# A change to a kernel

A Trainium2 kernel in Tile. Each change is traced through the code before it is run; then its result is given, and at the end why.

## The inputs

From the reference program:

~~~python
D_MODEL = 1024
BATCH = 1
SEQ = 512
DEPTH = 1
DEC_BATCH = 8
DEC_SEQ = 4
PAST_LEN = 4096
PAGE_SIZE = 128
LRU_WIDTH = D_MODEL // 2
LRU_HEADS = 8
LRU_HEAD_DIM = LRU_WIDTH // LRU_HEADS
LRU_CONV = 4
LRU_C = 8.0
SC_WIDTH = D_MODEL // 2
SC_CONV = 3
SSM_WIDTH = D_MODEL // 2
SSM_GROUP = 16
SSM_GROUPS = SSM_WIDTH // SSM_GROUP
SSM_STATE = 64
N_BRANCH = 3
D_FF = 4 * D_MODEL
N_IN = 2 * LRU_WIDTH + 3 * SC_WIDTH + SSM_WIDTH + N_BRANCH * D_MODEL
SPLITS = [LRU_WIDTH, 2 * LRU_WIDTH, 2 * LRU_WIDTH + SC_WIDTH, 2 * LRU_WIDTH + 2 * SC_WIDTH,
          2 * LRU_WIDTH + 3 * SC_WIDTH, 2 * LRU_WIDTH + 3 * SC_WIDTH + SSM_WIDTH]
ALPHA = (2 * DEPTH) ** 0.25
BETA = (8 * DEPTH) ** -0.25
LN_EPS = 1e-5
kernel_name = "hybrid_rglru_shortconv_s5_step"
F32 = jnp.float32
_first_inputs = setup_inputs
_narrow_inputs = setup_inputs
~~~

The reference program's inputs, by name, type and shape:

~~~text
x_prompt: float32 [1, 512, 1024]
x_sample: float32 [8, 4, 1024]
state_lru_conv: float32 [1, 8, 3, 512]
state_lru_h: float32 [1, 8, 512]
state_sconv: float32 [1, 8, 2, 512]
state_ssm_re: float32 [1, 8, 32, 64]
state_ssm_im: float32 [1, 8, 32, 64]
w_in: float32 [1, 1024, 6144]
conv_a_w: float32 [1, 4, 512]
conv_a_b: float32 [1, 512]
gate_x_w: float32 [1, 8, 64, 64]
gate_x_b: float32 [1, 512]
gate_a_w: float32 [1, 8, 64, 64]
gate_a_b: float32 [1, 512]
lru_lambda: float32 [1, 512]
conv_b_w: float32 [1, 3, 512]
ssm_a_re: float32 [1, 32, 64]
ssm_a_im: float32 [1, 32, 64]
ssm_log_dt: float32 [1, 32, 64]
ssm_b_re: float32 [1, 32, 64, 16]
ssm_b_im: float32 [1, 32, 64, 16]
ssm_c_re: float32 [1, 32, 16, 64]
ssm_c_im: float32 [1, 32, 16, 64]
ssm_d: float32 [1, 512]
glu_w: float32 [1, 512, 512]
glu_b: float32 [1, 512]
proj_a: float32 [1, 512, 1024]
proj_b: float32 [1, 512, 1024]
proj_c: float32 [1, 512, 1024]
w_out: float32 [1, 1024, 1024]
ln1_g: float32 [1, 1024]
ln1_b: float32 [1, 1024]
mlp_up: float32 [1, 1024, 4096]
mlp_down: float32 [1, 4096, 1024]
ln2_g: float32 [1, 1024]
ln2_b: float32 [1, 1024]
~~~

## The kernel

This version passes the check below. Parts that the changes do not touch are left out, as marked.

~~~python
import math
from contextlib import ExitStack
import numpy as np
import concourse.bass as bass
import concourse.tile as tile
from concourse import mybir
from concourse._compat import with_exitstack
from concourse.masks import make_identity
F32 = mybir.dt.float32
F32R = mybir.dt.float32r
I32 = mybir.dt.int32
AF = mybir.ActivationFunctionType
ALU = mybir.AluOpType
MUL, ADD, SUB = ALU.mult, ALU.add, ALU.subtract
D = 1024
NB, NS = 8, 4
TS = NB * NS
TP = 512
T = TS + TP
H2 = T // 2
HA = TS + TP // 2
HB = TP // 2
KT = D // 128
NCH = T // 4
ALPHA = 2.0 ** 0.25
EPS = 1e-5
MAGIC = 12582912.0
DFF = 4096
NG = DFF // 512
RAHEAD = 2
W2 = 1
AH1 = 4
CP = {}
# ... lines 34 to 39 left out
NCP = _o
ST = {"lc": 0, "lh": 108, "sc": 144, "sr": 216, "si": 360}
NST = 504
def z_blocks():
    us = [20, 21, 22, 23]
    xy = [b for c in range(4) for b in (c, 4 + c)]
    sb = [8, 9, 10, 11]
    cs = [b for c in range(4) for b in (12 + c, 16 + c)]
    return us, xy, sb, cs
@with_exitstack
def kernel_body(ctx: ExitStack, tc: tile.TileContext, I, O):
    nc = tc.nc
    V, S, G, PE = nc.vector, nc.scalar, nc.gpsimd, nc.tensor
    const = ctx.enter_context(tc.tile_pool(name="const", bufs=1))
    slot = ctx.enter_context(tc.tile_pool(name="slot", bufs=14))
    rawp = ctx.enter_context(tc.tile_pool(name="rawp", bufs=3))
    wp = ctx.enter_context(tc.tile_pool(name="wp", bufs=4))
    tp_ = ctx.enter_context(tc.tile_pool(name="tmp", bufs=4))
    small = ctx.enter_context(tc.tile_pool(name="small", bufs=6))
    psb = ctx.enter_context(tc.tile_pool(name="psb", bufs=4, space=bass.MemoryType.PSUM))
    ph1 = ExitStack()
    s1 = ph1.enter_context(tc.tile_pool(name="s1", bufs=1))
    s2 = ph1.enter_context(tc.tile_pool(name="s2", bufs=2))
    def stile(dt=F32, shape=(128, 4, T), name="s"):
        return slot.tile(list(shape), dt, tag="s", name=name)
    def ttile(n=T, name="t"):
        return tp_.tile([128, n], F32, tag="t", name=name)
    def big():
        return psb.tile([128, 2, 512], F32, tag="big", name="big")
    def flat(ps):
        return ps[:, :, 0:H2]
    def two(ap):
        return ap.rearrange("p (h n) -> p h n", h=2)
    NSUB = I["w"].shape[0]
    wst = {"raw": 0, "sub": 0, "r": {}, "hl": {}, "wp2": None, "cnt": -1, "ahead": 2}
    def w_load(i):
        r = rawp.tile([128, 1024], F32, tag="raw", name="raw")
        nc.sync.dma_start(out=r, in_=I["w"][i])
        wst["r"][i] = r
    def w_raw(i):
        while wst["raw"] <= min(i + RAHEAD, NSUB - 1):
            w_load(wst["raw"])
            wst["raw"] += 1
    def w_split(i):
        w_raw(i)
        r = wst["r"].pop(i)
        pool = wp
        if wst["wp2"] is not None:
            wst["cnt"] += 1
            if wst["cnt"] % (4 + W2) >= 4:
                pool = wst["wp2"]
        h = pool.tile([128, 1024], F32R, tag="wh", name="wh")
        l = pool.tile([128, 1024], F32R, tag="wl", name="wl")
        S.copy(h, r)
        V.tensor_tensor(l, r, h.bitcast(F32), op=SUB)
        wst["hl"][i] = (h, l)
    def wget(i, ahead=None):
        ahead = wst["ahead"] if ahead is None else ahead
        while wst["sub"] <= min(i + ahead, NSUB - 1):
            w_split(wst["sub"])
            wst["sub"] += 1
        return wst["hl"].pop(i)
    cur = [0]
    def wnext(ahead=None):
        r = wget(cur[0], ahead)
        cur[0] += 1
        return r
    def mm3(pairs, first, last, wh, wl, xh, xl):
        for oi, (w, x) in enumerate(((wh, xh), (wh, xl), (wl, xh))):
            for out, a, b in pairs:
                PE.matmul(out, w, x[:, a:b], start=first and oi == 0, stop=last and oi == 2)
    HALVES = ((0, H2), (H2, T))
    PHALVES = ((0, HA), (HA, T))
    def outs_flat(ps):
        return [(ps[:, h, 0:H2], h * H2, (h + 1) * H2) for h in range(2)]
    def outs_p(ps):
        return [(ps[:, 0, 0:HA], 0, HA), (ps[:, 1, TS:HA], HA, T)]
    warm = const.tile([128, 1], F32, name="warm")
    V.memset(warm, 0.0)
    S.activation(warm, warm, AF.Tanh)
    xr = [stile(name="xraw") for _ in range(2)]
    xh = [stile(F32R, name="xh") for _ in range(2)]
    xl = [stile(F32R, name="xl") for _ in range(2)]
    cp = const.tile([128, NCP], F32, name="cp")
    gw = const.tile([128, 2, 4, 128], F32, name="gw")
    def C(n, a=0, b=None):
        o, w = CP[n]
        return cp[:, o + a:o + (w if b is None else b)]
    st = const.tile([128, NST], F32, name="st")
    st_lc = st[:, 0:108].rearrange("p (c b k) -> p c b k", c=4, b=9)
# ... lines 130 to 133 left out
    UW = 384
    wu = {}
    for q in range(4):
        r = rawp.tile([128, 1024], F32, tag="raw", name="raw")
        if q == 0:
            for e in range(2):
                nc.sync.dma_start(out=xr[0][:, e], in_=I["xT"][:, e])
                nc.sync.dma_start(out=r[:, e * UW:(e + 1) * UW], in_=I["w"][q, :, e * UW:(e + 1) * UW])
        else:
            nc.sync.dma_start(out=xr[q // 2][:, 2 * (q % 2):2 * (q % 2) + 2], in_=I["xT"][:, 2 * q:2 * q + 2])
            nc.sync.dma_start(out=r[:, 0:2 * UW], in_=I["w"][q, :, 0:2 * UW])
        h = wp.tile([128, 1024], F32R, tag="wh", name="wh")
        l = wp.tile([128, 1024], F32R, tag="wl", name="wl")
        for e in range(2):
            k = 2 * q + e
            xv, xhv, xlv = (t[k // 4][:, k % 4] for t in (xr, xh, xl))
            ws = slice(e * UW, (e + 1) * UW)
            S.copy(xhv, xv)
            V.tensor_copy(h[:, ws], r[:, ws])
            V.tensor_tensor(l[:, ws], r[:, ws], h[:, ws].bitcast(F32), op=SUB)
            V.tensor_tensor(xlv, xv, xhv.bitcast(F32), op=SUB)
        wu[q] = (h, l)
    wst["raw"] = wst["sub"] = cur[0] = 4
    nc.sync.dma_start(out=cp, in_=I["cp"])
    nc.sync.dma_start(out=gw, in_=I["gw"])
    ident = const.tile([128, 128], F32, name="ident")
    make_identity(nc, ident)
    def X(k):
        return xh[k // 4][:, k % 4], xl[k // 4][:, k % 4]
    U = stile(shape=(128, 16, NCH), name="U")
    us_t = stile(shape=(128, 4, 4, NCH), name="us_t")
    def us_evac(ct, ps):
        for h in range(2):
            src = ps[:, h, 0:H2].rearrange("p (n s) -> p s n", s=4)
            dst = us_t[:, ct, :, h * (NCH // 2):(h + 1) * (NCH // 2)]
            (S.copy if h else V.tensor_copy)(dst, src)
    ups = [big() for _ in range(3)]
    for q in range(4):
        h, l = wu[q]
        for k2 in range(2):
            k = 2 * q + k2
            a, b = X(k)
            for ct in range(3):
                sl = slice(k2 * UW + ct * 128, k2 * UW + ct * 128 + 128)
                mm3(outs_flat(ups[ct]), k == 0, k == KT - 1, h[:, sl], l[:, sl], a, b)
    for ct in range(3):
        us_evac(ct, ups[ct])
    def tt(e, o, a, b, op):
        e.tensor_tensor(o, a, b, op=op)
    def ts(e, o, a, s0, s1_, op0, op1=None):
        if op1 is None:
            e.tensor_scalar(o, a, s0, None, op0=op0)
        else:
            e.tensor_scalar(o, a, s0, s1_, op0=op0, op1=op1)
    def ptile(n, name, dt=F32):
        return const.tile([128, n], dt, name=name)
    scr = {"o": 0}
    def stemp(n):
        o = scr["o"]
        scr["o"] += n
        return scr["t"][:, o:o + n]
    def precise_exp(dst, v, n, name):
        k = stemp(n)
        r = stemp(n)
        ii = ptile(n, name + "i", I32)
        ts(V, r, v, -87.0, 88.0, ALU.max, ALU.min)
        ts(V, k, r, 1.4426950408889634, MAGIC, MUL, ADD)
        ts(V, k, k, MAGIC, None, SUB)
        V.scalar_tensor_tensor(r, k, -0.693359375, r, op0=MUL, op1=ADD)
        V.scalar_tensor_tensor(r, k, 2.12194440e-4, r, op0=MUL, op1=ADD)
        cs = [1.0 / math.factorial(i) for i in range(8)]
        ts(V, dst, r, cs[7], cs[6], MUL, ADD)
        for c in cs[5::-1]:
            tt(V, dst, dst, r, MUL)
            ts(V, dst, dst, c, None, ADD)
        ts(V, ii, k, 127.0, 8388608.0, ADD, MUL)
        tt(V, dst, dst, ii.bitcast(F32), MUL)
    P = {}
    def params():
        scr["t"] = stile(shape=(128, 2176), name="scr")
        ev = stemp(20)
        ex = stemp(20)
        V.tensor_copy(ev[:, 0:16], C("ldt"))
        V.scalar_tensor_tensor(ev[:, 16:20], C("lam"), -1.0, C("lam"), op0=MUL, op1=ALU.min)
        precise_exp(ex, ev, 20, "e0")
        step, e = ex[:, 0:16], ex[:, 16:20]
# ... lines 220 to 232 left out
        V.scalar_tensor_tensor(sp, sp, 2.0, sq, op0=MUL, op1=ADD)
# ... lines 234 to 251 left out
        ts(V, kk, angf, 2.0 / math.pi, MAGIC, MUL, ADD)
        ts(V, kk, kk, MAGIC, None, SUB)
        c1 = float(np.float32(int(math.pi / 2 * 2048) / 2048.0))
        c2_ = math.pi / 2 - c1
# ... lines 256 to 261 left out
        sn = const.tile([128, 8, 16], F32, name="sn")
        cn = const.tile([128, 8, 16], F32, name="cn")
# ... lines 264 to 292 left out
        A_r = const.tile([128, 16, 4], F32, name="A_r")
        A_i = const.tile([128, 16, 4], F32, name="A_i")
        F_r = const.tile([128, 16, 4], F32, name="F_r")
        F_i = const.tile([128, 16, 4], F32, name="F_i")
        u1, u2 = stemp(16), stemp(16)
        def cmul(orr, oi, ar, ai, br, bi):
            tt(V, u1, ar, br, MUL)
            tt(V, u2, ai, bi, MUL)
            tt(V, orr, u1, u2, SUB)
            tt(V, u1, ar, bi, MUL)
            tt(V, u2, ai, br, MUL)
            tt(V, oi, u1, u2, ADD)
# ... lines 305 to 351 left out
    Y = stile(shape=(128, 16, NCH), name="Y")
    zc = stile(shape=(128, 4, 4, NCH), name="zc")
    SU = {}
    ssr = const.tile([128, 16, NB], F32, name="ssr")
    ssi = const.tile([128, 16, NB], F32, name="ssi")
    def ssm_pre(u):
        j0 = 2 * u
        bc = s1.tile([128, 2, 4, 32], F32, tag="bc", name="bc", bufs=2)
        nc.sync.dma_start(out=bc, in_=I["bc"][:, j0:j0 + 2])
        wt = s1.tile([128, 2, 2, 4, 32], F32, tag="wt", name="wt")
        oo = s2.tile([128, 2, 2, 4, 32], F32, tag="oo", name="oo")
        t1 = s1.tile([128, 2, 4, 32], F32, tag="xc", name="sp1")
        t2 = s1.tile([128, 2, 4, 32], F32, tag="xd", name="sp2")
        nci = s2.tile([128, 2, 32], F32, tag="nci", name="nci")
        sh = [128, 2, 4, 32]
        def cb(x):
            return x[:, j0:j0 + 2].unsqueeze(3).to_broadcast(sh)
        def bb(i):
            return bc[:, :, i].unsqueeze(2).to_broadcast(sh)
# ... lines 371 to 386 left out
    def ssm_a(u):
        q = SU[u]
        wt, bc, nci = q["wt"], q["bc"], q["nci"]
        pb = big()
# ... lines 391 to 395 left out
        W = s1.tile([128, 2, 2, 128], F32, tag="W", name="W")
# ... lines 397 to 401 left out
        M = s1.tile([128, 2, 128], F32, tag="M", name="M")
# ... lines 403 to 414 left out
    def ssm_b(u):
        q = SU[u]
        W = q["W"]
        j0 = 2 * u
        sps = []
        pb = big()
# ... lines 421 to 427 left out
        sr, si = sps[0][:, :, NB:], sps[1][:, :, NB:]
        er, ei = P["E_r"][:, j0:j0 + 2], P["E_i"][:, j0:j0 + 2]
        X_ = s1.tile([128, 2, 2, 128], F32, tag="X", name="X")
        a = s1.tile([128, 2, 128], F32, tag="xa", name="xa")
        b = s1.tile([128, 2, 128], F32, tag="xb", name="xb")
        c = s1.tile([128, 2, 128], F32, tag="xc", name="xc")
        d = s1.tile([128, 2, 128], F32, tag="xd", name="xd")
# ... lines 435 to 444 left out
        HP = s2.tile([128, 2, 2, 137], F32, tag="HP", name="HP")
# ... lines 446 to 457 left out
    def ssm_c(u):
        q = SU.pop(u)
        M, oo, HP = q["M"], q["oo"], q["HP"]
        b = big()
        y = b[:, 0, 0:2 * NCH].rearrange("p (j n) -> p j n", j=2)
        for j in range(2):
            PE.matmul(y[:, j], M[:, j], U[:, 2 * u + j], start=True, stop=False)
            PE.matmul(y[:, j], oo[:, 0, j].rearrange("p s c -> p (s c)"), HP[:, 0, j, 0:NCH], start=False, stop=False)
            PE.matmul(y[:, j], oo[:, 1, j].rearrange("p s c -> p (s c)"), HP[:, 1, j, 0:NCH], start=False, stop=True)
        S.activation(Y[:, 2 * u:2 * u + 2], y, AF.Gelu_apprx_tanh)
    def z_move(jj):
        for s in range(4):
            nc.sync.dma_start(out=zc[32 * jj:32 * jj + 32, :, s], in_=Y[32 * s:32 * s + 32, jj:16:4])
    def ssm_state():
# ... lines 472 to 475 left out
        a = s1.tile([128, 16, NB], F32, tag="xa", name="fa")
        b = s1.tile([128, 16, NB], F32, tag="xb", name="fb")
# ... lines 478 to 485 left out
    def z_tile(outs):
        h, l = wnext()
        for k in range(KT):
            a, b = X(k)
            sl = slice(k * 128, k * 128 + 128)
            mm3(outs, k == 0, k == KT - 1, h[:, sl], l[:, sl], a, b)
    ps = big()
# ... lines 493 to 495 left out
    def u_move(jj):
        for sx in range(4):
            nc.sync.dma_start(out=U[32 * sx:32 * sx + 32, jj:16:4], in_=us_t[32 * jj:32 * jj + 32, :, sx])
    SL, SH_, SSC = C("slc"), C("slh"), C("ssc")
# ... lines 500 to 503 left out
    def a_conv(ct, ps):
# ... lines 505 to 512 left out
        def w(k):
            return C("caw", 4 * k + ct, 4 * k + ct + 1)
        acc = ttile(568, "cacc")
        V.tensor_scalar(acc, xp[:, 0:568], w(0), C("cab", ct, ct + 1), op0=MUL, op1=ADD)
        for k in (1, 2):
            V.scalar_tensor_tensor(acc, xp[:, k:568 + k], w(k), acc, op0=MUL, op1=ADD)
        xc = ttile(T, "xc")
        V.scalar_tensor_tensor(xc[:, 0:TS].rearrange("p (b s) -> p b s", b=NB), xs[:, :, 3:7], w(3),
                               acc[:, 0:56].rearrange("p (b k) -> p b k", b=NB)[:, :, 0:4], op0=MUL, op1=ADD)
        V.scalar_tensor_tensor(xc[:, TS:T], xp[:, 59:571], w(3), acc[:, 56:568], op0=MUL, op1=ADD)
        xcs[ct] = xc
    def a_gate(ct):
        xc = xcs.pop(ct)
        hb, c2 = P["hb"], P["c2"]
        tx = ttile(T, "tx")
        for g in range(2):
            ps = big()
            for o, a, b in outs_flat(ps):
                PE.matmul(o, gw[:, g, ct], xc[:, a:b], start=True, stop=True)
            if g == 0:
                S.activation(two(tx), flat(ps), AF.Tanh, bias=hb[:, ct:ct + 1], scale=0.5)
                V.scalar_tensor_tensor(bx[:, ct], tx, 1.0, xc, op0=ADD, op1=MUL)
            else:
                ta = ttile(T, "ta")
                S.activation(two(ta), flat(ps), AF.Tanh, bias=hb[:, 4 + ct:5 + ct], scale=0.5)
                S.activation(aT[:, ct], ta, AF.Tanh, bias=c2[:, ct:ct + 1], scale=c2[:, ct:ct + 1])
    AQ = {}
    def a_sqrt():
        AQ["q"] = stile(name="q")
        S.activation(AQ["q"], aT, AF.Sqrt, scale=-1.0)
    def a_coef(ct):
        r = ttile(T, "r")
        ts(G, r, aT[:, ct], -1.0, 1.0, MUL, ADD)
        V.reciprocal(r, r)
        ts(G, aT[:, ct], r, 2.0, -1.0, MUL, ADD)
        tt(V, r, r, AQ["q"][:, ct], MUL)
        tt(V, bx[:, ct], bx[:, ct], r, MUL)
    def a_scan():
        tm = s1.tile([128, 4, NB], F32, tag="tm", name="tm")
        prev = C("slh").rearrange("p (c b) -> p c b", c=4)
        for s in range(4):
            tt(V, tm, aT[:, :, s:TS:4], prev, MUL)
            prev = bx[:, :, s:TS:4]
            tt(V, prev, tm, prev, ADD)
        S.copy(st_lh[:, :, 0:NB], prev)
        for ct in range(4):
            V.tensor_tensor_scan(bx[:, ct, TS:T], aT[:, ct, TS:T], bx[:, ct, TS:T], 0.0, op0=MUL, op1=ADD)
        S.copy(st_lh[:, :, NB:NB + 1], bx[:, :, T - 1:T])
        AQ["ah"], AQ["al"] = stile(F32R, name="ah"), stile(F32R, name="al")
    def a_out(ct):
        ah, al = AQ["ah"], AQ["al"]
        tt(V, gy[:, ct], gy[:, ct], bx[:, ct], MUL)
        S.copy(ah[:, ct], gy[:, ct])
        tt(V, al[:, ct], gy[:, ct], ah[:, ct].bitcast(F32), SUB)
    side = {}
    def at(i, f, *a):
        side.setdefault(i, []).append((f, a))
    def run_side(i):
        for f, a in side.pop(i, []):
            f(*a)
    U0 = 13
# ... lines 574 to 590 left out
    for ct in range(4):
        ps = big()
        z_tile(outs_p(ps))
        a_conv(ct, ps)
        run_side(ti)
        ti += 1
        ps = big()
        z_tile(outs_flat(ps))
        S.activation(two(gy[:, ct]), flat(ps), AF.Gelu_apprx_tanh)
        run_side(ti)
        ti += 1
    sbt = stile(name="sbt")
    for ct in range(4):
        ps = big()
        z_tile(outs_flat(ps))
        S.copy(two(sbt[:, ct]), flat(ps))
        run_side(ti)
        ti += 1
    bh, bl = stile(F32R, name="bh"), stile(F32R, name="bl")
    for ct in range(4):
        ps = big()
        z_tile(outs_p(ps))
        sc = ttile(T, "sc")
        S.copy(sc[:, 0:TS], ps[:, 0, 0:TS])
        S.copy(two(sc[:, TS:T]), ps[:, :, TS:HA])
        run_side(ti)
        ti += 1
        ps = big()
        z_tile(outs_p(ps))
        up = ttile(562, "up")
        us_ = up[:, 0:48].rearrange("p (b k) -> p b k", b=NB)
        V.tensor_copy(us_[:, :, 0:2], SSC[:, 16 * ct:16 * ct + 16].rearrange("p (b k) -> p b k", b=NB))
        V.memset(up[:, 48:50], 0.0)
        tt(V, us_[:, :, 2:6], ps[:, 0, 0:TS].rearrange("p (b s) -> p b s", b=NB),
           sc[:, 0:TS].rearrange("p (b s) -> p b s", b=NB), MUL)
        tt(V, two(up[:, 50:562]), ps[:, :, TS:HA], two(sc[:, TS:T]), MUL)
        S.copy(st_sc[:, ct, 0:NB], us_[:, :, 4:6])
        S.copy(st_sc[:, ct, NB], up[:, 560:562])
        def w(k):
            return C("cbw", 4 * k + ct, 4 * k + ct + 1)
        acc = ttile(560, "bacc")
        V.tensor_scalar(acc, up[:, 0:560], w(0), None, op0=MUL)
        V.scalar_tensor_tensor(acc, up[:, 1:561], w(1), acc, op0=MUL, op1=ADD)
        vv = ttile(T, "vv")
        V.scalar_tensor_tensor(vv[:, 0:TS].rearrange("p (b s) -> p b s", b=NB), us_[:, :, 2:6], w(2),
                               acc[:, 0:48].rearrange("p (b k) -> p b k", b=NB)[:, :, 0:4], op0=MUL, op1=ADD)
        V.scalar_tensor_tensor(vv[:, TS:T], up[:, 50:562], w(2), acc[:, 48:560], op0=MUL, op1=ADD)
        tt(V, vv, vv, sbt[:, ct], MUL)
        S.copy(bh[:, ct], vv)
        tt(V, bl[:, ct], vv, bh[:, ct].bitcast(F32), SUB)
        run_side(ti)
        ti += 1
    m = [stile(name="m") for _ in range(2)]
    def k4(ps_outs, W, c, kh, kl):
        h, l = W
        for k in range(4):
            sl = slice(k * 256 + c * 128, k * 256 + c * 128 + 128)
            mm3(ps_outs, k == 0, k == 3, h[:, sl], l[:, sl], kh[:, k], kl[:, k])
    def merge(kh, kl, first, out=None):
        nonlocal ti
        W = None
        for mt in range(8):
            g = big()
            z_tile(outs_flat(g))
            if mt % 2 == 0:
                W = wnext()
            p = big()
            k4(outs_flat(p), W, mt % 2, kh, kl)
            th = ttile(T, "th")
            S.activation(two(th), flat(g), AF.Tanh, scale=0.5)
            dst = m[mt // 4][:, mt % 4]
            if first:
                V.scalar_tensor_tensor(two(dst), two(th), 1.0, flat(p), op0=ADD, op1=MUL)
            else:
                V.scalar_tensor_tensor(two(th), two(th), 1.0, flat(p), op0=ADD, op1=MUL)
                tt(G if out is None else V, dst, dst, th, ADD)
            if out is not None:
                hd, ld = (t[mt // 4][:, mt % 4] for t in out)
                S.mul(hd, dst, 0.5)
                V.scalar_tensor_tensor(ld, dst, 0.5, hd.bitcast(F32), op0=MUL, op1=SUB)
            run_side(ti)
            ti += 1
    merge(bh, bl, True)
    merge(AQ["ah"], AQ["al"], False)
    for i in sorted(side):
        run_side(i)
    ph1.close()
    wst["wp2"] = ctx.enter_context(tc.tile_pool(name="wp2", bufs=W2))
    wst["ahead"] = 2 + W2
    zf = zc.rearrange("p c s n -> p c (s n)")
    zh, zl = stile(F32R, name="zh"), stile(F32R, name="zl")
    for ct in range(4):
        S.copy(zh[:, ct], zf[:, ct])
        tt(V, zl[:, ct], zf[:, ct], zh[:, ct].bitcast(F32), SUB)
    ch, cl = stile(F32R, name="ch"), stile(F32R, name="cl")
    W = None
    for ct in range(4):
        if ct % 2 == 0:
            W = wnext()
        ps = big()
        k4(outs_flat(ps), W, ct % 2, zh, zl)
        th = ttile(T, "th")
        S.activation(two(th), flat(ps), AF.Tanh, bias=P["hb"][:, 8 + ct:9 + ct], scale=0.5)
        V.scalar_tensor_tensor(th, th, 1.0, zf[:, ct], op0=ADD, op1=MUL)
        tv = th.rearrange("p (s n) -> p n s", s=4)
        cv, dv = (t[:, ct].rearrange("p (n s) -> p n s", s=4) for t in (ch, cl))
        S.mul(cv, tv, 0.5)
        V.scalar_tensor_tensor(dv, tv, 0.5, cv.bitcast(F32), op0=MUL, op1=SUB)
    mh = [stile(F32R, name="mh") for _ in range(2)]
    ml = [stile(F32R, name="ml") for _ in range(2)]
    merge(ch, cl, False, (mh, ml))
    nc.sync.dma_start(out=O["st"], in_=st)
    x1 = [stile(name="x1") for _ in range(2)]
    for a in range(2):
        nc.sync.dma_start(out=x1[a][:, :, 0:HA], in_=I["xT"][:, 4 * a:4 * a + 4, 0:HA])
    xtok = stile(shape=(128, 2, 1024), name="xtok")
    nc.sync.dma_start(out=xtok, in_=I["xB"].rearrange("(t p) d -> p t d", t=2))
    x1h = [stile(F32R, name="x1h") for _ in range(2)]
    x1l = [stile(F32R, name="x1l") for _ in range(2)]
    def pair_ap(t, mp, a, b):
        return t[mp // 2][:, 2 * (mp % 2):2 * (mp % 2) + 2, a:b]
    TOK = ((0, 32), (32, 160), (160, 288), (288, 416), (416, 544))
    L = {}
    epst = const.tile([128, 1], F32, name="epst")
    V.memset(epst, EPS)
    l1g = const.tile([128, 8], F32, name="l1g")
    ts(V, l1g, C("l1g"), -0.5, None, MUL)
    def ln_T(t):
        c0, c1 = TOK[t]
        n = c1 - c0
        tp = big()
        for ft in range(8):
            o = 128 * (ft % 4)
            PE.transpose(tp[0:n, ft // 4, o:o + 128], x1[ft // 4][:, ft % 4, c0:c1], ident)
        bs = small.tile([128, 2, 6], F32, tag="bs", name="bs")
        for h in range(2):
            V.bn_stats(bs[0:n, h], tp[0:n, h])
        L[t] = [n, tp, bs]
    def ln_rstd(n, bs):
        mv = small.tile([128, 2], F32, tag="mv", name="mv")
        V.bn_aggr(mv[0:n], bs[0:n])
        rs = small.tile([128, 4], F32, tag="rs", name="rs")
        v, y, q, nm = (rs[0:n, i:i + 1] for i in range(4))
        mu = mv[0:n, 0:1]
        S.activation(y, mv[0:n, 1:2], AF.Sqrt, bias=epst[0:n])
        ts(V, v, mv[0:n, 1:2], EPS, None, ADD)
        V.reciprocal(y, y)
        V.scalar_tensor_tensor(q, y, v, y, op0=MUL, op1=MUL)
        V.scalar_tensor_tensor(y, q, 3.0, y, op0=SUB, op1=MUL)
        return mu, y, nm
    def ln1_N(t):
        n, tp, bs = L[t]
        mu, y, nm = ln_rstd(n, bs)
        V.scalar_tensor_tensor(nm, mu, -1.0, y, op0=MUL, op1=MUL)
        xn = stile(shape=(128, 2, 512), name="xn")
        S.activation(xn[0:n], tp[0:n], AF.Identity, bias=nm, scale=y)
        L[t] = [n, xn]
    def ln1_B(t):
        n, xn = L.pop(t)
        c0, c1 = TOK[t]
        tq = big()
        for ft in range(8):
            o = 128 * (ft % 4)
            PE.transpose(tq[:, ft // 4, o:o + n], xn[0:n, ft // 4, o:o + 128], ident[0:n, 0:n])
        for ft in range(8):
            o = 128 * (ft % 4)
            dst, src = x1[ft // 4][:, ft % 4, c0:c1], tq[:, ft // 4, o:o + n]
            if ft % 2:
                S.activation(dst, src, AF.Identity, bias=C("l1b", ft, ft + 1), scale=l1g[:, ft:ft + 1])
            else:
                V.tensor_scalar(dst, src, l1g[:, ft:ft + 1], C("l1b", ft, ft + 1), op0=MUL, op1=ADD)
        for a in range(2):
            S.copy(x1h[a][:, :, c0:c1], x1[a][:, :, c0:c1])
            tt(G, x1l[a][:, :, c0:c1], x1[a][:, :, c0:c1], x1h[a][:, :, c0:c1].bitcast(F32), SUB)
    def kmm(outs, W, nk, kw, c, xs, k0, K):
        h, l = W
        for k in range(nk):
            sl = slice(k * kw + c, k * kw + c + 128)
            kk = k0 + k
            mm3(outs, kk == 0, kk == K - 1, h[:, sl], l[:, sl], xs[0][kk // 4][:, kk % 4], xs[1][kk // 4][:, kk % 4])
    def tokmm(out, W, xs, k0, K, c0, first):
        h, l = W
        for k in range(2):
            kk = k0 + k
            xa, xb = (x[kk // 4][:, kk % 4, c0:c0 + 128] for x in xs)
            sl = slice(512 * k, 512 * k + 512)
            for oi, (x, w) in enumerate(((xa, h), (xa, l), (xb, h))):
                PE.matmul(out, x, w[:, sl], start=first and kk == 0 and oi == 0, stop=kk == K - 1 and oi == 2)
    def wo_A():
        for mp in range(4):
            ps = big()
            for e in range(2):
                kmm([(ps[:, e, 0:HA], 0, HA)], wnext(), KT, 128, 0, (mh, ml), 0, KT)
            r = pair_ap(x1, mp, 0, HA)
            V.scalar_tensor_tensor(r, r, ALPHA, ps[:, :, 0:HA], op0=MUL, op1=ADD)
    bsB = [small.tile([128, 2, 6], F32, tag="bs", name="bs") for _ in range(2)]
    wob = {}
    def wo_B(i):
        c, q = divmod(i, 4)
        if q == 0:
            wob[c] = big()
        W = wnext()
        for t in range(2):
            tokmm(wob[c][:, t], W, (mh, ml), 2 * q, KT, HA + 128 * t, True)
        if q == 3:
            for t in range(2):
                r = xtok[:, t, 512 * c:512 * c + 512]
                V.scalar_tensor_tensor(r, r, ALPHA, wob[c][:, t], op0=MUL, op1=ADD)
                V.bn_stats(bsB[t][:, c], r)
            if c == 1:
                for t in range(2):
                    L[3 + t] = [128, xtok[:, t].rearrange("p (h n) -> p h n", h=2), bsB[t]]
    wo_A()
    wst["ahead"] = AH1
    sides = {0: [(ln_T, 0), (ln1_N, 0), (ln_T, 1), (ln1_N, 1)], 1: [(ln_T, 2), (ln1_N, 2)], 2: [(ln1_B, 0)],
             3: [(ln1_B, 1)], 4: [(ln1_B, 2)]}
    for i in range(8):
        wo_B(i)
        for f, a in sides.get(i, []):
            f(a)
    gb = stile(shape=(128, 2, 1024), name="gb")
    nc.sync.dma_start(out=gb, in_=I["ln2"].partition_broadcast(128))
    ts(G, gb[:, 0], gb[:, 0], -0.5, None, MUL)
    fs = {}
    def up_tile(g, f, lo, hi):
        if g not in fs:
            fs[g] = ([stile(F32R, name="fh")], [stile(F32R, name="fl")])
        fh, fl = fs[g][0][0], fs[g][1][0]
        ps = big()
        t = ttile(T, "rl")
        tv = t[:, 0:hi - lo]
        if hi - lo == T:
            kmm(outs_flat(ps), wnext(), KT, 128, 0, (x1h, x1l), 0, KT)
            S.activation(two(tv), flat(ps), AF.Relu)
        else:
            kmm([(ps[:, 0, 0:hi - lo], lo, hi)], wnext(), KT, 128, 0, (x1h, x1l), 0, KT)
            S.activation(tv, ps[:, 0, 0:hi - lo], AF.Relu)
        tt(V, tv, tv, tv, MUL)
        S.copy(fh[:, f, lo:hi], tv)
        tt(V, fl[:, f, lo:hi], tv, fh[:, f, lo:hi].bitcast(F32), SUB)
    def down(g):
        for mp in range(4):
            W = wnext()
            for e in range(2):
                ps = big()
                kmm(outs_flat(ps), W, 4, 256, 128 * e, fs[g], 0, 4)
                dst = two(x1[mp // 2][:, 2 * (mp % 2) + e])
                V.scalar_tensor_tensor(dst, dst, ALPHA if g == 0 else 1.0, flat(ps), op0=MUL, op1=ADD)
        fs.pop(g)
    sides = {0: [(ln1_N, 3), (ln1_N, 4)], 3: [(ln1_B, 3)], 4: [(ln1_B, 4)]}
    for i in range(8):
        up_tile(i // 4, i % 4, 0, HA)
        for f, a in sides.get(i, []):
            f(a)
    wst["ahead"] = 2 + W2
    for i in range(8):
        up_tile(i // 4, i % 4, HA, T)
    for g in range(2, NG):
        down(g - 2)
        for f in range(4):
            up_tile(g, f, 0, T)
    def downh(Ws, g, a, b, ln=()):
        n = b - a
        for mp in range(4):
            ps = big()
            for e in range(2):
                kmm([(ps[:, e, 0:n], a, b)], Ws[mp], 4, 256, 128 * e, fs[g], 0, 4)
            r = pair_ap(x1, mp, a, b)
            V.tensor_tensor(r, r, ps[:, :, 0:n], op=ADD)
            if mp < len(ln):
                ln_T(ln[mp])
                ln2_N(ln[mp])
    def ln2_N(t):
        n, *tp, bs = L.pop(t)
        if len(tp) == 1:
            tp = (tp[0][0:n, 0], tp[0][0:n, 1]) if t == 0 else tp[0]
        c0, c1 = TOK[t]
        mu, y, nm = ln_rstd(n, bs)
        if t in (1, 2):
            V.scalar_tensor_tensor(nm, mu, -1.0, y, op0=MUL, op1=MUL)
        yo = stile(shape=(128, 2, 512), name="yo")
        if t in (1, 2):
            S.activation(yo[0:n], tp[0:n], AF.Identity, bias=nm, scale=y)
            tt(G, yo[0:n], yo[0:n], gb[0:n, 0].rearrange("p (h n) -> p h n", h=2), MUL)
            tt(G, yo[0:n], yo[0:n], gb[0:n, 1].rearrange("p (h n) -> p h n", h=2), ADD)
            nc.gpsimd.dma_start(out=O["y"][c0:c1], in_=yo[0:n].rearrange("p h n -> p (h n)"))
        else:
            for h in range(2):
                v = yo[0:n, h]
                V.scalar_tensor_tensor(v, tp[h], mu, gb[0:n, 0, 512 * h:512 * h + 512], op0=SUB, op1=MUL)
                V.scalar_tensor_tensor(v, v, y, gb[0:n, 1, 512 * h:512 * h + 512], op0=MUL, op1=ADD)
                nc.sync.dma_start(out=O["y"][c0:c1, 512 * h:512 * h + 512], in_=v)
    def wslot():
        i = cur[0]
        cur[0] += 1
        assert wst["sub"] == i
        w_raw(i)
        wst["sub"] += 1
        r = wst["r"].pop(i)
        t = stile(F32R, shape=(128, 2, 1024), name="w7")
        S.copy(t[:, 0], r)
        V.tensor_tensor(t[:, 1], r, t[:, 0].bitcast(F32), op=SUB)
        return t[:, 0], t[:, 1]
    def toklast(out, c, c0):
        for e in range(2):
            h, l = W7[2 * c + e]
            for k in range(4):
                xa, xb = (x[0][:, k, c0:c0 + 128] for x in fs[g7])
                sl = slice(256 * k, 256 * k + 256)
                for oi, (x, w) in enumerate(((xa, h), (xa, l), (xb, h))):
                    PE.matmul(out[:, 256 * e:256 * e + 256], x, w[:, sl], start=False, stop=e == 1 and k == 3 and oi == 2)
    g6, g7 = NG - 2, NG - 1
    W6 = [wnext(0) for _ in range(4)]
    downh(W6, g6, 0, HA)
    W7 = [wslot() for _ in range(4)]
    downh(W7, g7, 0, HA)
    downh(W6, g6, HA, T, (1, 2, 0))
    for t in (3, 4):
        c0, c1 = TOK[t]
        ps = [big() for _ in range(2)]
        bs = small.tile([128, 2, 6], F32, tag="bs", name="bs")
        for c in range(2):
            for ft in range(4):
                PE.matmul(ps[c][:, 0, 128 * ft:128 * ft + 128], x1[c][:, ft, c0:c1], ident, start=ft == 0, stop=False)
            toklast(ps[c][:, 0], c, c0)
            V.bn_stats(bs[:, c], ps[c][:, 0])
        L[t] = [128, ps[0][:, 0], ps[1][:, 0], bs]
        ln2_N(t)
def _layout(i):
    f = np.float32
    def A(n):
        return np.asarray(i[n], dtype=f)
    x = np.concatenate([A("x_sample").reshape(TS, D), A("x_prompt").reshape(TP, D)], axis=0)
    xT = x.T.reshape(KT, 128, T).transpose(1, 0, 2)
    w_in = A("w_in")[0]
    def k8(w, cols):
        return w[:, cols].reshape(8, 128, -1).transpose(1, 0, 2).reshape(128, -1)
    def blk(w, b):
        return k8(w, slice(128 * b, 128 * b + 128))
    def k4(w, c):
        return w[:, 256 * c:256 * c + 256].reshape(4, 128, 256).transpose(1, 0, 2).reshape(128, 1024)
    us, xy, sb, cs = z_blocks()
    subs = []
    u3 = w_in[:, 128 * us[0]:128 * us[0] + 384].reshape(4, 2, 128, 384).transpose(0, 2, 1, 3).reshape(4, 128, 768)
    for q in range(4):
        subs.append(np.concatenate([u3[q], np.zeros((128, 256), f)], axis=1))
    subs.append(blk(w_in, us[3]))
    for b in xy + sb + cs:
        subs.append(blk(w_in, b))
    pj = {"a": A("proj_a")[0], "b": A("proj_b")[0], "c": A("proj_c")[0]}
    def merge(base, p):
        for mt in range(8):
            subs.append(blk(w_in, base + mt))
            if mt % 2 == 0:
                subs.append(k4(p, mt // 2))
    merge(32, pj["b"])
    merge(24, pj["a"])
    glu = A("glu_w")[0]
    for c in range(2):
        subs.append(k4(glu, c))
    merge(40, pj["c"])
    wo = A("w_out")[0]
    for b in range(8):
        subs.append(blk(wo, b))
    for c in range(2):
        for q in range(4):
            t = wo[256 * q:256 * q + 256, 512 * c:512 * c + 512]
            subs.append(t.reshape(2, 128, 512).transpose(1, 0, 2).reshape(128, 1024))
    mu, md = A("mlp_up")[0], A("mlp_down")[0]
    def ups(g):
        for b in range(4):
            subs.append(blk(mu, 4 * g + b))
    def downs(g):
        for c in range(4):
            subs.append(k4(md[512 * g:512 * g + 512], c))
    for _ in range(2):
        ups(0)
        ups(1)
    for g in range(2, NG):
        downs(g - 2)
        ups(g)
    downs(NG - 2)
    downs(NG - 1)
    w = np.stack(subs)
    def fm(v):
        return v.reshape(-1, 128).T
    def gp(v):
        return v.reshape(16, 128).T
    cols = {
        "caw": np.concatenate([fm(A("conv_a_w")[0, k]) for k in range(4)], axis=1),
        "cab": fm(A("conv_a_b")[0]), "gxb": fm(A("gate_x_b")[0]), "gab": fm(A("gate_a_b")[0]),
        "lam": fm(A("lru_lambda")[0]),
        "cbw": np.concatenate([fm(A("conv_b_w")[0, k]) for k in range(3)], axis=1),
        "glb": fm(A("glu_b")[0]), "l1g": fm(A("ln1_g")[0]), "l1b": fm(A("ln1_b")[0]),
        "slc": A("state_lru_conv")[0].reshape(NB, 3, 4, 128).transpose(3, 2, 0, 1).reshape(128, 96),
        "slh": A("state_lru_h")[0].reshape(NB, 4, 128).transpose(2, 1, 0).reshape(128, 32),
        "ssc": A("state_sconv")[0].reshape(NB, 2, 4, 128).transpose(3, 2, 0, 1).reshape(128, 64),
        "are": gp(A("ssm_a_re")[0]), "aim": gp(A("ssm_a_im")[0]), "ldt": gp(A("ssm_log_dt")[0]),
        "d": np.tile(A("ssm_d")[0].reshape(16, 32).T, (4, 1)),
        "h0r": A("state_ssm_re")[0].reshape(NB, 16, 128).transpose(2, 1, 0).reshape(128, 128),
        "h0i": A("state_ssm_im")[0].reshape(NB, 16, 128).transpose(2, 1, 0).reshape(128, 128),
    }
    cp = np.concatenate([cols[n] for n in CP], axis=1)
    gw = np.zeros((2, 4, 2, 64, 2, 64), f)
    for g, n in enumerate(("gate_x_w", "gate_a_w")):
        a = A(n)[0].reshape(4, 2, 64, 64)
        for e in range(2):
            gw[g, :, e, :, e, :] = a[:, e]
    gw = gw.reshape(2, 4, 128, 128).transpose(2, 0, 1, 3)
    bc = np.zeros((2, 64, 16, 4, 2, 16), f)
    for q, (n, tr) in enumerate((("ssm_b_re", 0), ("ssm_b_im", 0), ("ssm_c_re", 1), ("ssm_c_im", 1))):
        a = A(n)[0]
        if tr:
# ... lines 1004 to 1007 left out
    bc = bc.reshape(128, 16, 4, 32)
    ln2 = np.stack([A("ln2_g")[0], A("ln2_b")[0]])
    d = {"xT": xT, "xB": x[HA:], "w": w, "cp": cp, "gw": gw, "bc": bc, "ln2": ln2}
    return {k: np.ascontiguousarray(v) for k, v in d.items()}
def _unlayout(y, st):
    lc = st[:, 0:108].reshape(128, 4, 9, 3).transpose(2, 3, 1, 0).reshape(9, 3, 512)
    lh = st[:, 108:144].reshape(128, 4, 9).transpose(2, 1, 0).reshape(9, 512)
    sc = st[:, 144:216].reshape(128, 4, 9, 2).transpose(2, 3, 1, 0).reshape(9, 2, 512)
    sr = st[:, 216:360].reshape(128, 16, 9).transpose(2, 1, 0).reshape(9, 32, 64)
    si = st[:, 360:504].reshape(128, 16, 9).transpose(2, 1, 0).reshape(9, 32, 64)
    ys, yp = y[:TS].reshape(NB, NS, D), y[TS:].reshape(1, TP, D)
    states = (lc, lh, sc, sr, si)
    return (yp, ys) + tuple(np.ascontiguousarray(s[8:9][None]) for s in states) + \
        tuple(np.ascontiguousarray(s[0:8][None]) for s in states)
def kernel(**inputs):
    import concourse.bacc as _bacc
    from concourse.bass_utils import run_bass_kernel_spmd as _run
    nc = _bacc.Bacc("TRN2", target_bir_lowering=False, num_devices=1)
    lay = _layout(inputs)
    arrays = {f"in_{k}_dram": v for k, v in lay.items()}
    I = {k: nc.dram_tensor(f"in_{k}_dram", v.shape, F32, kind="ExternalInput").ap() for k, v in lay.items()}
    O = {
        "y": nc.dram_tensor("out_0_dram", (T, D), F32, kind="ExternalOutput").ap(),
        "st": nc.dram_tensor("out_1_dram", (128, NST), F32, kind="ExternalOutput").ap(),
# ... lines 1032 to 1034 left out
    r = _run(nc, [arrays], core_ids=[0])
    return _unlayout(np.asarray(r.results[0]["out_0_dram"]), np.asarray(r.results[0]["out_1_dram"]))
~~~

## The check

Each version is built for the chip and then run in the instruction-level simulator with its race detector on. The run must end, and the outputs must be finite and agree with the reference within bounds. A version can fail by a data race, a semaphore race, a deadlock, NaN or inf, wrong values, a read of memory that it has not written, or a refusal by the build. The simulator fills memory that was never written with NaN and refuses most reads of bytes that still belong to an earlier tile. Tile gives a tile its slot at its first write; tiles of one tag take their slots in the order in which the code first writes them, while other ready work may be reordered; a deadlock over slots is found when the kernel is built. The race detector takes semaphore waits and drains, with what follows from them, as order. Queue order serves between TensorE's matmuls and transposes, except in the row-tile case below; on another engine it does not order a compute instruction's write after an earlier compute instruction's read, whatever the distance. It also counts as data races, when nothing orders them, two engines on one PSUM bank and 32-partition quadrant, reads included; two matmuls from different row tiles of one tiling mode into one bank and quadrant; and two Pool instructions in which different Q7 cores both read or both write the same 16 partitions, the cores being counted from each operand's start partition. A wait on an engine's compute instruction covers its earlier compute instructions. Most reads of SBUF or PSUM bytes last written under another tensor's name are refused, padding included.

## Change 1, to the kernel above

~~~diff
--- before.py
+++ after.py
@@ -71,7 +71,7 @@
     def two(ap):
         return ap.rearrange("p (h n) -> p h n", h=2)
     NSUB = I["w"].shape[0]
-    wst = {"raw": 0, "sub": 0, "r": {}, "hl": {}, "wp2": None, "cnt": -1, "ahead": 2}
+    wst = {"raw": 0, "sub": 0, "r": {}, "hl": {}, "wp2": None, "cnt": -1, "ahead": 2, "lim": NSUB}
     def w_load(i):
         r = rawp.tile([128, 1024], F32, tag="raw", name="raw")
         nc.sync.dma_start(out=r, in_=I["w"][i])
@@ -83,6 +83,11 @@
     def w_split(i):
         w_raw(i)
         r = wst["r"].pop(i)
+        h, l = wtile()
+        S.copy(h, r)
+        V.tensor_tensor(l, r, h.bitcast(F32), op=SUB)
+        wst["hl"][i] = (h, l)
+    def wtile():
         pool = wp
         if wst["wp2"] is not None:
             wst["cnt"] += 1
@@ -90,12 +95,10 @@
                 pool = wst["wp2"]
         h = pool.tile([128, 1024], F32R, tag="wh", name="wh")
         l = pool.tile([128, 1024], F32R, tag="wl", name="wl")
-        S.copy(h, r)
-        V.tensor_tensor(l, r, h.bitcast(F32), op=SUB)
-        wst["hl"][i] = (h, l)
+        return h, l
     def wget(i, ahead=None):
         ahead = wst["ahead"] if ahead is None else ahead
-        while wst["sub"] <= min(i + ahead, NSUB - 1):
+        while wst["sub"] <= min(i + ahead, wst["lim"] - 1):
             w_split(wst["sub"])
             wst["sub"] += 1
         return wst["hl"].pop(i)
@@ -675,6 +678,8 @@
     for i in sorted(side):
         run_side(i)
     ph1.close()
+    srp = ctx.enter_context(tc.tile_pool(name="srp", bufs=1))
+    upp = ctx.enter_context(tc.tile_pool(name="upp", bufs=1))
     wst["wp2"] = ctx.enter_context(tc.tile_pool(name="wp2", bufs=W2))
     wst["ahead"] = 2 + W2
     zf = zc.rearrange("p c s n -> p c (s n)")
@@ -828,27 +833,140 @@
         tt(V, tv, tv, tv, MUL)
         S.copy(fh[:, f, lo:hi], tv)
         tt(V, fl[:, f, lo:hi], tv, fh[:, f, lo:hi].bitcast(F32), SUB)
-    def down(g):
-        for mp in range(4):
-            W = wnext()
-            for e in range(2):
-                ps = big()
-                kmm(outs_flat(ps), W, 4, 256, 128 * e, fs[g], 0, 4)
-                dst = two(x1[mp // 2][:, 2 * (mp % 2) + e])
-                V.scalar_tensor_tensor(dst, dst, ALPHA if g == 0 else 1.0, flat(ps), op0=MUL, op1=ADD)
-        fs.pop(g)
     sides = {0: [(ln1_N, 3), (ln1_N, 4)], 3: [(ln1_B, 3)], 4: [(ln1_B, 4)]}
     for i in range(8):
         up_tile(i // 4, i % 4, 0, HA)
         for f, a in sides.get(i, []):
             f(a)
-    wst["ahead"] = 2 + W2
+    wst["lim"] = cur[0] + 8
     for i in range(8):
         up_tile(i // 4, i % 4, HA, T)
+    X1 = [[t[i] for t in (x1h, x1l)] for i in range(2)]
+    N1, N2 = slice(0, H2), slice(H2, T)
+    Tt = [stile(F32R, shape=(128, 2, 4, H2), name="Tt") for _ in range(4)]
+    def t_make():
+        sr = srp.tile([128, 2, 4, H2], F32, tag="sr", name="sr")
+        u, v = sr[:, 0], sr[:, 1]
+        def put(i, t):
+            S.copy(Tt[i][:, 0], t)
+            V.tensor_tensor(Tt[i][:, 1], t, Tt[i][:, 0].bitcast(F32), op=SUB)
+        tt(V, u, x1[0][:, :, N2], x1[0][:, :, N1], SUB)
+        put(0, u)
+        tt(V, v, x1[1][:, :, N2], u, SUB)
+        put(1, v)
+        tt(V, u, x1[1][:, :, N2], x1[0][:, :, N2], SUB)
+        put(2, u)
+        tt(V, v, x1[1][:, :, N1], v, SUB)
+        put(3, v)
+    def B(i, n):
+        return [x[:, :, n] for x in X1[i]]
+    def Tx(i):
+        return [Tt[i][:, 0], Tt[i][:, 1]]
+    wq = {"prep": [], "n": 0, "live": 0, "t": []}
+    def pump():
+        while wq["live"] < 4 + W2 and wq["n"] < len(wq["prep"]):
+            wq["t"].append(wq["prep"][wq["n"]]())
+            wq["n"] += 1
+            wq["live"] += 1
+    def take():
+        pump()
+        return wq["t"].pop(0)
+    def done():
+        wq["live"] -= 1
+        pump()
+    def raw(i):
+        w_raw(i)
+        return wst["r"][i]
+    def split(src, n=1024):
+        h, l = wtile()
+        S.copy(h[:, 0:n], src)
+        V.tensor_tensor(l[:, 0:n], src, h[:, 0:n].bitcast(F32), op=SUB)
+        return h, l
+    def add_plain(i):
+        wq["prep"].append(lambda: split(raw(i)))
+    def add_pair(i):
+        sd = {}
+        def p_s():
+            a, b = raw(i), raw(i + 1)
+            sr = srp.tile([128, 2048], F32, tag="sr", name="sr")
+            A11, A12, A21, A22 = a[:, 0:512], a[:, 512:], b[:, 0:512], b[:, 512:]
+            S1, S2, S3, S4 = (sr[:, 512 * q:512 * q + 512] for q in range(4))
+            tt(G, S1, A21, A22, ADD)
+            tt(G, S2, S1, A11, SUB)
+            tt(G, S3, A11, A21, SUB)
+            tt(G, S4, A12, S2, SUB)
+            sd["s"] = sr
+            return split(sr[:, 0:1024])
+        wq["prep"] += [lambda: split(raw(i)), lambda: split(raw(i + 1)[:, 512:], 512), p_s,
+                       lambda: split(sd["s"][:, 1024:])]
+    def prod(out, W, o, x, first, last):
+        h, l = W
+        for k in range(4):
+            sl = slice(o + 128 * k, o + 128 * k + 128)
+            for oi, (w, y) in enumerate(((h, x[0]), (h, x[1]), (l, x[0]))):
+                PE.matmul(out, w[:, sl], y[:, k], start=first and k == 0 and oi == 0, stop=last and k == 3 and oi == 2)
+    def up_pair(g, q):
+        if g not in fs:
+            fs[g] = ([stile(F32R, name="fh")], [stile(F32R, name="fl")])
+        fh, fl = fs[g][0][0], fs[g][1][0]
+        pa, pb = big(), big()
+        al, ga, be, de = pa[:, 0, 0:H2], pa[:, 1, 0:H2], pb[:, 0, 0:H2], pb[:, 1, 0:H2]
+        t = [ttile(T, "rl") for _ in range(2)]
+        pp = upp.tile([128, 2, H2], F32, tag="pp", name="pp")
+        p1, p5 = pp[:, 0], pp[:, 1]
+        Wa = take()
+        prod(al, Wa, 0, B(0, N1), True, True)
+        S.copy(p1, al)
+        Wz = take()
+        prod(de, Wz, 0, Tx(3), True, True)
+        done()
+        Ws = take()
+        prod(ga, Ws, 0, Tx(0), True, True)
+        S.copy(p5, ga)
+        prod(be, Ws, 512, Tx(1), True, True)
+        done()
+        u = upp.tile([128, H2], F32, tag="u", name="u")
+        tt(V, u, be, p1, ADD)
+        prod(al, Wa, 512, B(1, N1), False, True)
+        done()
+        S.activation(t[0][:, N1], al, AF.Relu)
+        Wt = take()
+        prod(ga, Wt, 512, B(1, N2), False, True)
+        tt(V, t[0][:, N2], ga, u, ADD)
+        prod(be, Wt, 0, Tx(2), False, True)
+        done()
+        tt(V, p1, be, p1, ADD)
+        tt(V, t[1][:, N1], de, p1, ADD)
+        tt(V, t[1][:, N2], p1, p5, ADD)
+        for e in range(2):
+            f, v = 2 * q + e, t[e]
+            w = v[:, N2] if e == 0 else v
+            S.activation(w, w, AF.Relu)
+            S.activation(v, v, AF.Square)
+            S.copy(fh[:, f], v)
+            tt(V, fl[:, f], v, fh[:, f].bitcast(F32), SUB)
+    def down_mp(g, mp, W):
+        for e in range(2):
+            ps = big()
+            kmm(outs_flat(ps), W, 4, 256, 128 * e, fs[g], 0, 4)
+            dst = two(x1[mp // 2][:, 2 * (mp % 2) + e])
+            V.scalar_tensor_tensor(dst, dst, ALPHA if g == 0 else 1.0, flat(ps), op0=MUL, op1=ADD)
+    t_make()
+    base = cur[0]
     for g in range(2, NG):
-        down(g - 2)
-        for f in range(4):
-            up_tile(g, f, 0, T)
+        for q in range(2):
+            add_plain(base)
+            add_plain(base + 1)
+            add_pair(base + 2)
+            base += 4
+    for g in range(2, NG):
+        for q in range(2):
+            for mp in (2 * q, 2 * q + 1):
+                down_mp(g - 2, mp, take())
+                done()
+            up_pair(g, q)
+        fs.pop(g - 2)
+    cur[0] = base
     def downh(Ws, g, a, b, ln=()):
         n = b - a
         for mp in range(4):
@@ -899,6 +1017,8 @@
                 sl = slice(256 * k, 256 * k + 256)
                 for oi, (x, w) in enumerate(((xa, h), (xa, l), (xb, h))):
                     PE.matmul(out[:, 256 * e:256 * e + 256], x, w[:, sl], start=False, stop=e == 1 and k == 3 and oi == 2)
+    wst["sub"] = cur[0]
+    wst["lim"] = NSUB
     g6, g7 = NG - 2, NG - 1
     W6 = [wnext(0) for _ in range(4)]
     downh(W6, g6, 0, HA)
@@ -967,8 +1087,11 @@
         ups(0)
         ups(1)
     for g in range(2, NG):
-        downs(g - 2)
-        ups(g)
+        for q in range(2):
+            for c in (2 * q, 2 * q + 1):
+                subs.append(k4(md[512 * (g - 2):512 * (g - 1)], c))
+            for b in (2 * q, 2 * q + 1):
+                subs.append(blk(mu, 4 * g + b))
     downs(NG - 2)
     downs(NG - 1)
     w = np.stack(subs)
~~~

### Trace

1. The diff in order.
   - `wst` gains `"lim"`. `wtile()` is carved out of `w_split` (tags "wh"/"wl"), and `wget` is bounded by `lim`.
   - After `ph1.close()`: pools `srp` and `upp`, one buffer each.
   - `down(g)` goes. `lim = cur[0] + 8` replaces `ahead = 2 + W2`.
   - New: four `Tt` tiles of tag "s" in pool `slot`, `t_make`, the queue `wq`, `add_pair`, `prod`, `up_pair` (PSUM `pa`, `pb`; SBUF `pp`, `u`, two "rl") and `down_mp`.
   - The main loop interleaves two `down_mp` with one `up_pair`, and `fs.pop(g - 2)` comes after both.
   - `sub` and `lim` are reset before `W6`. `_layout` interleaves `k4(md…)` and `blk(mu…)` two by two.

2. Is the algebra right? `blk` lays out 8 k-tiles of 128 columns, so `a[:, 0:512]` is A11 (feature block 2q, contraction half 1), `a[:, 512:]` is A12, and `b` holds A21, A22.
   - The T operands are T1=B12−B11, T2=B22−T1, T3=B22−B12 and −T4=B21−T2. S1 to S4 are Winograd's.
   - `al` = A11·B11 + A12·B21 = C11.
   - `u` = M1+M6. `ga` = S1·T1 + S4·B22, and `ga + u` = C12.
   - `be` becomes M6+M7 and `p1` becomes M1+M6+M7. Adding `de` = A22·(B21−T2) gives C21; adding `p5` = M5 gives C22.
   - `p5` is copied before `ga` receives S4·B22. Values hold.

3. Do two accumulations share a PSUM bank? `big` is [128, 2, 512] F32, so each half is one 2 KiB bank. `al`, `ga`, `be` and `de` occupy four different banks. The second product into `al` has `start` false and no other `first_mm` hits that bank, so by the Trainium skill's PSUM page the set bits make it add. The ScalarE read of `al` in between touches the same tile, so Tile orders it against the later matmul.

4. Weight indices: after eight `up_tile` calls `cur[0]` = base and `sub` has stopped at `lim` = base. Each (g, q) uses 4 rows: two `k4`, two `blk`, matching `_layout`. 6·2·4 = 48 rows, then `cur[0] = base` and `sub = cur[0]`, so `wslot`'s `assert wst["sub"] == i` is met after the four `wnext(0)`.

5. Raw tiles: `rawp` has 3 buffers. `raw(i+1)` issues the load of i+3 while i, i+1 and i+2 hold the three buffers, and the last reader of i and i+1 is the later `p_s`. `p_s` needs i and i+1 only, both loaded, so the load waits without a cycle. `srp` holds 2048 of 2176 elements under the same tag; all 2048 are written by S1 to S4 before `split` reads them. GpSimd sees only SBUF operands.

6. Space: `srp` 8704 + `upp` 2176+1088 + `wp2` 8192 = 20160 B. The printed `ph1` tiles freed before (bc 2×1024, wt 2048, W 2048, X 2048, M, xa to xd, tm, oo 2×2048, HP 2×2192, nci) come to about 22 KB. No refusal shows here.

7. How many slots of tag "s" are live at `t_make`? The pool is `bufs=14` and the diff does not change it. Counting tiles that still have later accessors:
   - `x1`: 2 (down accumulates into it to the end).
   - `x1h`, `x1l`: 4 (`B(…)` reads them in every `up_pair`).
   - `gb`: 1 (read by `ln2_N`; first written before the first `up_tile`).
   - `fs[0]`: 2 and `fs[1]`: 2, filled by the two loops of eight `up_tile`.
   That is 11. `xtok` and the `xn` tiles are finished by `ln1_B(4)`. Three slots remain, and `Tt` wants four: 15 in all.

8. Who can free a slot for `Tt[3]`? `x1`, `x1h`, `x1l`, `gb` and `fs[1]` are all needed later than group 2's products. `Tt[0]` to `Tt[2]` are read by all twelve `up_pair` calls. The only candidate is `fs[0]`, whose last readers are `down_mp(0, 3, …)` at g=2, q=1, after `up_pair(2, 0)` in the code.

9. Can `down_mp(0, 2)` and `(0, 3)` run ahead of `up_pair(2, 0)`? That pair has `prod(de, Wz, 0, Tx(3), True, True)`, which reads `Tt[3]`.
   - PSUM tag "big": `pb` is first written by that very product. The `ps` tiles of `down_mp(0, 2)` and `(0, 3)` share the tag and are first written later in the code, so they get no slot before `pb` does.
   - So `Tt[3]` waits for `fs[0]`, `fs[0]` for `down_mp(0, 3)`, that for its `ps`, `ps` for `pb`'s first write, and that write for `Tt[3]`. The circle is closed.

10. Could a reordering put `be` into `pb` before `de`, opening the chain? Suppose it does, and `fs[0]` is released. Then 9 + 4 = 13 are live, and `fs[2]` wants two: 15 again. `fl` of group 2 would then wait for `fs[1]`, read through `down_mp(1, 3)`, after `up_pair(3, 0)`, whose "rl" tiles need slots: `tp_` has 4, held by the v tiles of (2, 0) and (2, 1), which wait for `fl`. Without `t[0]` and `t[1]`, `pa` and `pb` of (3, 0) stay held, and only two "big" slots remain. In the written order the demand is higher still: `fs[0]`, `fs[1]` and `fs[2]` together give 7 + 6 + 4 = 17 of 14. The removed `down(g)` finished all four `mp` before the next group's `fh` and `fl` were written; that relief has gone.

11. Other places: `rl` uses two of four, `pp` and `u` are written before read, `t[1]` is written in both halves before its Relu, and `fh` takes all of `v`.

12. Weighing: arithmetic, layout and space close. The slot count does not: 15 live tiles of tag "s" at `t_make` against 14, with the release of the only freeable pair behind a product that needs the missing tile. The builder should find this as a slot deadlock, before any simulation. The slight doubt is how far reordering stretches.

Verdict before the run: it deadlocks (chance of passing: 4 in 100).

### Result

The version deadlocked.

~~~text
DeadlockException: Deadlock detected!
Tile Tt_6145 (needed by I-6157, InstTensorCopy from kernel.py::851) is waiting for a slot of tag 's' of pool 'slot' (bufs=14); all of that tag's slots are held by Tt_6142, Tt_6143, Tt_6144, fh_5522, fh_5711, fl_5523, fl_5712, gb_5519, x1_4963, x1_4964, x1h_4969, x1h_4970, x1l_4971, x1l_4972.
Tile sr_6183 (needed by I-6184, InstTensorTensor from kernel.py::185) is waiting for a slot of tag 'sr' (without tag= or offset=, a tile's tag is its name) of pool 'srp' (bufs=1); all of that tag's slots are held by sr_6146.
Tile raw_6177 (needed by I-6178, InstDMACopy from kernel.py::77) is waiting for a slot of tag 'raw' (without tag= or offset=, a tile's tag is its name) of pool 'rawp' (bufs=3); all of that tag's slots are held by raw_6159, raw_6165, raw_6171.
If the tiles on a line above must be live at the same time, raise bufs= for their tag or give some of them another tag.
  line 1156, in kernel: with tile.TileContext(nc) as tc:
~~~

## Why change 1 failed

Another version passed the same check. Against the failing version:

~~~diff
--- before.py
+++ after.py
@@ -813,9 +813,6 @@
         wo_B(i)
         for f, a in sides.get(i, []):
             f(a)
-    gb = stile(shape=(128, 2, 1024), name="gb")
-    nc.sync.dma_start(out=gb, in_=I["ln2"].partition_broadcast(128))
-    ts(G, gb[:, 0], gb[:, 0], -0.5, None, MUL)
     fs = {}
     def up_tile(g, f, lo, hi):
         if g not in fs:
@@ -874,8 +871,8 @@
     def done():
         wq["live"] -= 1
         pump()
-    def raw(i):
-        w_raw(i)
+    def raw(i, j):
+        w_raw(j)
         return wst["r"][i]
     def split(src, n=1024):
         h, l = wtile()
@@ -883,11 +880,11 @@
         V.tensor_tensor(l[:, 0:n], src, h[:, 0:n].bitcast(F32), op=SUB)
         return h, l
     def add_plain(i):
-        wq["prep"].append(lambda: split(raw(i)))
+        wq["prep"].append(lambda: split(raw(i, i)))
     def add_pair(i):
         sd = {}
         def p_s():
-            a, b = raw(i), raw(i + 1)
+            a, b = raw(i, i), raw(i + 1, i)
             sr = srp.tile([128, 2048], F32, tag="sr", name="sr")
             A11, A12, A21, A22 = a[:, 0:512], a[:, 512:], b[:, 0:512], b[:, 512:]
             S1, S2, S3, S4 = (sr[:, 512 * q:512 * q + 512] for q in range(4))
@@ -897,51 +894,56 @@
             tt(G, S4, A12, S2, SUB)
             sd["s"] = sr
             return split(sr[:, 0:1024])
-        wq["prep"] += [lambda: split(raw(i)), lambda: split(raw(i + 1)[:, 512:], 512), p_s,
-                       lambda: split(sd["s"][:, 1024:])]
-    def prod(out, W, o, x, first, last):
+        wq["prep"] += [lambda: split(raw(i, i)), p_s, lambda: split(sd["s"][:, 1024:]),
+                       lambda: split(raw(i + 1, i)[:, 512:], 512)]
+    def prod(out, W, o, x):
         h, l = W
         for k in range(4):
             sl = slice(o + 128 * k, o + 128 * k + 128)
             for oi, (w, y) in enumerate(((h, x[0]), (h, x[1]), (l, x[0]))):
-                PE.matmul(out, w[:, sl], y[:, k], start=first and k == 0 and oi == 0, stop=last and k == 3 and oi == 2)
+                PE.matmul(out, w[:, sl], y[:, k], start=k == 0 and oi == 0, stop=k == 3 and oi == 2)
     def up_pair(g, q):
         if g not in fs:
             fs[g] = ([stile(F32R, name="fh")], [stile(F32R, name="fl")])
         fh, fl = fs[g][0][0], fs[g][1][0]
-        pa, pb = big(), big()
-        al, ga, be, de = pa[:, 0, 0:H2], pa[:, 1, 0:H2], pb[:, 0, 0:H2], pb[:, 1, 0:H2]
         t = [ttile(T, "rl") for _ in range(2)]
-        pp = upp.tile([128, 2, H2], F32, tag="pp", name="pp")
-        p1, p5 = pp[:, 0], pp[:, 1]
+        uu = upp.tile([128, 4, H2], F32, tag="uu", name="uu")
+        p1, u2, u3, u4 = (uu[:, i] for i in range(4))
+        def mk():
+            return big()[:, 0, 0:H2]
+        P1 = mk()
         Wa = take()
-        prod(al, Wa, 0, B(0, N1), True, True)
-        S.copy(p1, al)
+        prod(P1, Wa, 0, B(0, N1))
+        S.copy(p1, P1)
+        Ws = take()
+        P5 = mk()
+        prod(P5, Ws, 0, Tx(0))
+        P6 = mk()
+        prod(P6, Ws, 512, Tx(1))
+        done()
+        tt(V, u2, P6, p1, ADD)
+        tt(V, u4, P5, u2, ADD)
+        Wt = take()
+        P7 = mk()
+        prod(P7, Wt, 0, Tx(2))
+        tt(V, u3, P7, u2, ADD)
+        tt(V, t[1][:, N2], P7, u4, ADD)
+        P4 = mk()
         Wz = take()
-        prod(de, Wz, 0, Tx(3), True, True)
+        prod(P4, Wz, 0, Tx(3))
         done()
-        Ws = take()
-        prod(ga, Ws, 0, Tx(0), True, True)
-        S.copy(p5, ga)
-        prod(be, Ws, 512, Tx(1), True, True)
+        tt(V, t[1][:, N1], P4, u3, ADD)
+        P2 = mk()
+        prod(P2, Wa, 512, B(1, N1))
         done()
-        u = upp.tile([128, H2], F32, tag="u", name="u")
-        tt(V, u, be, p1, ADD)
-        prod(al, Wa, 512, B(1, N1), False, True)
+        tt(V, t[0][:, N1], P2, p1, ADD)
+        P3 = mk()
+        prod(P3, Wt, 512, B(1, N2))
         done()
-        S.activation(t[0][:, N1], al, AF.Relu)
-        Wt = take()
-        prod(ga, Wt, 512, B(1, N2), False, True)
-        tt(V, t[0][:, N2], ga, u, ADD)
-        prod(be, Wt, 0, Tx(2), False, True)
-        done()
-        tt(V, p1, be, p1, ADD)
-        tt(V, t[1][:, N1], de, p1, ADD)
-        tt(V, t[1][:, N2], p1, p5, ADD)
+        tt(V, t[0][:, N2], P3, u4, ADD)
         for e in range(2):
             f, v = 2 * q + e, t[e]
-            w = v[:, N2] if e == 0 else v
-            S.activation(w, w, AF.Relu)
+            S.activation(v, v, AF.Relu)
             S.activation(v, v, AF.Square)
             S.copy(fh[:, f], v)
             tt(V, fl[:, f], v, fh[:, f].bitcast(F32), SUB)
@@ -1019,6 +1021,9 @@
                     PE.matmul(out[:, 256 * e:256 * e + 256], x, w[:, sl], start=False, stop=e == 1 and k == 3 and oi == 2)
     wst["sub"] = cur[0]
     wst["lim"] = NSUB
+    gb = stile(shape=(128, 2, 1024), name="gb")
+    nc.sync.dma_start(out=gb, in_=I["ln2"].partition_broadcast(128))
+    ts(G, gb[:, 0], gb[:, 0], -0.5, None, MUL)
     g6, g7 = NG - 2, NG - 1
     W6 = [wnext(0) for _ in range(4)]
     downh(W6, g6, 0, HA)
~~~

Tag "s" has `bufs=14`, and the message lists 14 holders: three `Tt`, two `fh`, two `fl`, `gb`, two each of `x1`, `x1h`, `x1l`. The fourth tile of `Tt = [... for _ in range(4)]`, Tt_6145, is the fifteenth. The rule, from the message, is that a tag needs at least as many slots as it has tiles live at the same time.

Only `fs[0]` (likely fh_5522 and fl_5523) could free one, after `down_mp(0, 3)`, whose weight row is base + 5. Counting loads from `raw(base)`, that row is likely raw_6177. It waits for a raw slot; raw_6159 and raw_6165, likely rows base + 2 and base + 3, are kept for `p_s`. `p_s` writes sr_6183, but `srp` has one buffer, sr_6146, still read by `put(3, v)`, the copy into Tt_6145. The circle closes.

The passing version moves `gb` below the main loop: 10 + 4 = 14, so Tt_6145 gets its slot, sr_6146 is released and the chain opens. That cures the shortage. It also gives each product of `up_pair` its own PSUM tile, queues `p_s` second in `add_pair`, and passes `i` to `w_raw` in `raw(i + 1, i)`, so row `i + 3` (base + 5 for the first pair) is no longer requested before `p_s`. Which of these edits alone suffices is not run. In the earlier kernel no `Tt` existed, and `down(g)` freed a group before the next.

On a chip. The build stops while the instructions are being ordered, so no program exists and nothing reaches a chip.

The trace in hindsight. The forecast was right. Steps 7 and 8 decided it: 11 live, three slots free, four wanted, `fs[0]` the only release. Step 5 is false: "so the load waits without a cycle". That load, likely raw_6177, waits on `p_s`, which waits on sr_6146, held until Tt_6145 is written; it is part of the printed circle. Step 9 closes the circle through PSUM "big"; the message lists no "big" tile, so that link is plausible but unprinted. Step 10 is a guess about reordering; its demand of 17 falls to 16 in the passing version, which keeps the interleave of `down_mp` and `up_pair` and passes, so a demand above 14 is no fault by itself when a release can come first. The doubt about reordering in step 12 is settled.

To carry over. When a change adds tiles to a shared tag, count the tiles live together against `bufs`, then trace the one release through every other limited pool it needs, here `rawp` and `srp`, including load-ahead.
